# A change to a kernel

A Trainium2 kernel in Tile. Each change is traced through the code before it is run; then its result is given, and at the end why.

## The inputs

From the reference program:

~~~python
D_MODEL = 1024
BATCH = 1
SEQ = 512
DEPTH = 1
MIX_WIDTH = D_MODEL
MLSTM_WIDTH = MIX_WIDTH // 2
ATTN_WIDTH = MIX_WIDTH - MLSTM_WIDTH
MLSTM_HEADS = 4
MLSTM_HEAD_DIM = MLSTM_WIDTH // MLSTM_HEADS
MLSTM_QKV_BLOCK = 4
MLSTM_CONV = 5
MLSTM_CHUNK = 64
ATTN_HEAD_DIM = 64
ATTN_HEADS = ATTN_WIDTH // ATTN_HEAD_DIM
DILATED_PATTERNS = ((128, 1), (512, 4), (2048, 16))
ATTN_BLOCK = 64
REL_BUCKETS = 32
REL_MAX_DIST = 1024
N_EXPERTS = 16
EC_CAPACITY_FACTOR = 2
D_FF_EXPERT = 2 * D_MODEL
NORM_EPS = 1e-6
N_MOD = 6
PROJ_WIDTHS = (MLSTM_WIDTH, MLSTM_WIDTH, MLSTM_HEADS, MLSTM_HEADS, MLSTM_HEADS, MLSTM_HEADS,
               ATTN_WIDTH, ATTN_WIDTH, ATTN_WIDTH)
PROJ_TOTAL = sum(PROJ_WIDTHS)
DEPTH_2 = 2
N_META = 16
CHUNK = 128
PAD = (-N_META) % CHUNK
RET_HEADS = 4
RET_DK = 48
RET_DV = 96
RET_QK = RET_HEADS * RET_DK
RET_W = RET_HEADS * RET_DV
POOL_WINDOWS = (2, 4, 8, 16)
POOL_GROUP = 64
POOL_W = len(POOL_WINDOWS) * POOL_GROUP
FOX_HEADS = 6
FOX_DH = 64
def setup_inputs(seed=0):
    out = dict(first_inputs(seed))
    for name, value in second_inputs(seed + 1).items():
        if name != "x":
            out[name + "_2"] = value
    return out
def setup_inputs(seed=0):
    import zlib
    import numpy as np
    out = dict(_drawn_inputs(seed))
    spreads = {}
    factors = {'b_ada': 2.781,
     'norm1_g': 7.167,
     'conv_b': 5.921,
     'b_igate': 8.0,
     'mlstm_norm_g': 8.0,
     'mlstm_skip': 8.0,
     'q_norm_g': 8.0,
     'k_norm_g': 8.0,
     'rel_bias': 4.047,
     'norm2_g': 7.776,
     'b_router': 8.0,
     'ln_emb_g_2': 5.21,
     'ln_emb_b_2': 5.007,
     'ret_gn_g_2': 8.0,
     'ln1_g_2': 3.84,
     'ln1_b_2': 3.758,
     'ln2_g_2': 4.111,
     'ln2_b_2': 3.891}
    for name, (base, spread) in spreads.items():
        noise = np.random.default_rng([zlib.crc32(name.encode()), seed]).standard_normal(out[name].shape)
        drawn = base * np.exp(spread * noise) if base else spread * noise
        out[name] = jnp.asarray(drawn.astype(out[name].dtype))
    for name, factor in factors.items():
        out[name] = (out[name] * factor).astype(out[name].dtype)
    return out
~~~

## The kernel

This version passes the check below. Parts that the changes do not touch are left out, as marked.

~~~python
import math
from contextlib import ExitStack
import numpy as np
import concourse.bass as bass
import concourse.bacc as bacc
import concourse.tile as tile
from concourse import mybir
from concourse.bass_utils import run_bass_kernel_spmd
F32 = mybir.dt.float32
F32R = mybir.dt.float32r
AF = mybir.ActivationFunctionType
OP = mybir.AluOpType
AX = mybir.AxisListType
PSUM = bass.MemoryType.PSUM
DRAM = bass.MemoryType.DRAM
LNEXP = "natural_log_exp_and_others"
D = 1024
T = 512
KD = 8
L2 = 528
NE = 16
CAP = 64
FE = 2048
FF = 2816
NF = 22
STEP1 = 4.0
ALPHA = 4.0 ** 0.25
NEG = -1e30
def _fm(w):
    k, m = w.shape
    return np.ascontiguousarray(
        w.reshape(k // 128, 128, m // 128, 128).transpose(2, 1, 0, 3)).reshape(m // 128, 128, k)
def _padcols(w, groups, width):
    out = np.zeros((w.shape[0], len(groups) * width), np.float32)
    for i, (a, b) in enumerate(groups):
        out[:, i * width:i * width + b - a] = w[:, a:b]
    return out
def _col(v):
    v = np.asarray(v, np.float32).reshape(-1)
    return v.reshape(-1, 128).T
class _Cols:
    def __init__(self):
        self.at, self.parts, self.n = {}, [], 0
    def add(self, name, arr):
        full = np.zeros((128, arr.shape[1]), np.float32)
        full[:arr.shape[0]] = arr
        self.at[name] = (self.n, arr.shape[1])
        self.parts.append(full)
        self.n += arr.shape[1]
    def done(self):
        return np.ascontiguousarray(np.concatenate(self.parts, axis=1))
MIX_ORDER = [0, 1, 2, 3, 4, 7, 5, 8, 6, 9, 12, 13, 14, 15, 10, 11]
GATE_ROWS = {"if": 0, "ib": 32, "ff": 64, "fb": 96}
def _bucket_consts():
    d = np.arange(1024) - 511
    n = np.abs(d)
    half, exact = 16, 8
    lr = np.log(np.maximum(n, 1).astype(np.float32) / np.float32(exact)) / np.float32(math.log(1024 / exact))
    large = np.minimum(exact + (lr * (half - exact)).astype(np.int32), half - 1)
    b = np.where(d > 0, half, 0) + np.where(n < exact, n, large)
    oh = np.zeros((33, 1024), np.float32)
    oh[b, np.arange(1024)] = 1.0
    mult = (n <= 64).astype(int) + ((n <= 256) & (n % 4 == 0)) + (n % 16 == 0)
    oh[32] = np.where(mult > 0, np.log(np.maximum(mult, 1)), NEG)
    return oh
def _host(inp):
    a = {k: np.asarray(v) for k, v in inp.items()}
    A = {}
# ... lines 69 to 83 left out
    blk = np.zeros((128, 12, 128), np.float32)
# ... lines 85 to 93 left out
        A[n] = np.ascontiguousarray(
            a[s][0].reshape(NE, 8, 128, 4, 512).transpose(0, 3, 2, 1, 4)).reshape(NE * 4, 128, 4096)
# ... lines 96 to 136 left out
    c.add("qg", np.tile(a["q_norm_g"][0], 2)[:, None])
    c.add("kg", np.tile(a["k_norm_g"][0], 2)[:, None])
# ... lines 139 to 172 left out
    A["c_slot"] = np.concatenate([np.tile(np.arange(64.0), (128, 1)), (p % 64)[:, None]], axis=1).astype(np.float32)
# ... lines 174 to 189 left out
    for g in range(4):
        r = slice(64 * (g % 2), 64 * (g % 2) + 64)
        ic[r, g // 2, :16] = 1.0 / np.minimum(np.arange(16) + 1, win[g])
        ic[r, g // 2, 16] = 1.0 / win[g]
    A["c_icnt"] = ic
    return A, c.at
def _drain(g):
    for _ in g:
        pass
_END = object()
class _Job:
    def __init__(self, keys, prep, run):
        self.keys, self.prep, self.run, self.ready, self.open = keys, prep, run, None, 1
class _Stream:
    def __init__(self, ahead):
        self.ahead, self.jobs, self.cur, self.tails, self.now = ahead, [], None, [], 0.0
        self.done = set()
    def add(self, key, prep, run):
        self.jobs.append(_Job(key if isinstance(key, list) else [key], prep, run))
    def left(self):
        return bool(self.cur or self.jobs or self.tails)
    def prep(self, n=None):
        for j in self.jobs[:self.ahead if n is None else n]:
            if j.ready is None:
                j.ready = (j.prep(),)
    def tail(self, g, job=None):
        job = job or self.cur[0]
        w = next(g, None)
        if w is not None:
            job.open += 1
            self.tails.append((self.now + w, job, g))
    def _close(self, job):
        job.open -= 1
        if job.open == 0:
            self.done.update(job.keys)
    def _one(self):
        idle = not (self.cur or self.jobs)
        for t in list(self.tails):
            if idle or t[0] <= self.now:
                self.tails.remove(t)
                self.tail(t[2], t[1])
                self._close(t[1])
                return 0.0
        if self.cur is None:
            if not self.jobs:
                return 0.0
            self.prep(1)
            j = self.jobs.pop(0)
            self.cur = (j, j.run(j.ready[0]))
            self.prep(self.ahead - 1)
        c = next(self.cur[1], _END)
        if c is _END:
            j, self.cur = self.cur[0], None
            self._close(j)
            return 0.0
        if c is None:
            return None
        self.now += c
        return c
    def step(self, us):
        while us > 0 and self.left():
            c = self._one()
            if c is None:
                return
            us -= c
    def until(self, key):
        while key not in self.done:
            if not self.left():
                raise RuntimeError(f"no job {key}")
            self._one()
    def finish(self, keep=0):
        while self.cur or len(self.jobs) > keep or (self.tails and not keep):
            self._one()
    def weave(self, g, first, us):
        self.step(first)
        while self.left():
            next(g, None)
            self.step(us)
        _drain(g)
def _pipe(units):
    live = []
    while True:
        live = [u for u in live if next(u, _END) is not _END]
        u = next(units, None)
        if u is not None:
            next(u)
            live.append(u)
        if not live:
            return
        yield
class _K:
    def __init__(self, nc, tc, A, at, out, dbg=None):
        self.nc, self.tc, self.A, self.at, self.out = nc, tc, A, at, out
        self.dbg = dbg or {}
        self.flip = 0
    def col(self, name, i=0, n=1, p=128):
        o = self.at[name][0]
        return self.cols[:p, o + i:o + i + n]
    def lnexp(self):
        self.tc.keep_in_program_order(self.nc.scalar.preload_act_table_set(LNEXP))
    def dump(self, name, ap):
        if name in self.dbg:
            self.nc.sync.dma_start(self.dbg[name], ap)
    def split_w(self, w, n):
        nc = self.nc
        hi = self.spl.tile([128, 1024], F32R, name="whi", tag="whi", bufs=self.nspl)
        lo = self.spl.tile([128, 1024], F32R, name="wlo", tag="wlo", bufs=self.nspl)
        nc.scalar.activation(hi[:, :n], w, AF.Copy)
        nc.vector.tensor_sub(lo[:, :n], w, hi[:, :n].bitcast(F32))
        return hi, lo
    def split_x(self, hi, lo, src):
        nc = self.nc
        nc.scalar.activation(hi, src, AF.Copy)
        nc.vector.tensor_sub(lo, src, hi.bitcast(F32))
    def build(self):
        nc, tc, A = self.nc, self.tc, self.A
        with ExitStack() as ctx:
            self.cp = ctx.enter_context(self.pool("cp"))
            self.dr = ctx.enter_context(tc.tile_pool(name="dr", bufs=1, space=DRAM))
            self.h = self.cp.tile([128, KD, L2], F32, name="h")
# ... lines 310 to 320 left out
    def pool(self, name, **k):
        return self.tc.tile_pool(name=name, bufs=1, reuse_waits="tile", **k)
    def consts(self):
        nc, A = self.nc, self.A
        self.cols = self.cp.tile([128, A["cols"].shape[1]], F32, name="cols")
        nc.scalar.dma_start(self.cols, A["cols"])
        self.ident = self.cp.tile([128, 128], F32, name="ident")
        nc.scalar.dma_start(self.ident, A["c_ident"])
        self.ones = self.cp.tile([128, 128], F32, name="ones")
        nc.vector.memset(self.ones, 1.0)
        self.eps6 = self.cp.tile([128, 1], F32, name="eps6")
        nc.vector.memset(self.eps6, 1e-6)
        self.eps5 = self.cp.tile([128, 1], F32, name="eps5")
        nc.vector.memset(self.eps5, 1e-5)
        self.mod = self.cp.tile([128, 48], F32, name="mod")
        self.zero32 = self.cp.tile([128, 1], F32, name="zero")
        nc.vector.memset(self.zero32, 0.0)
    def rsqrt(self, r, x, scale, eps, c=1.0, tmp=None):
        nc = self.nc
        t = self.wk("rs")[:r.shape[0], :r.shape[1]] if tmp is None else tmp
        eps, ev = eps
        nc.scalar.activation(t, x, AF.Ln, bias=eps, scale=scale)
        nc.scalar.activation(r, t, AF.Exp, scale=-0.5)
        nc.scalar.activation(t, r, AF.Square)
        nc.vector.scalar_tensor_tensor(t, x, ev / scale, t, op0=OP.add, op1=OP.mult)
        nc.vector.tensor_scalar(t, t, -0.5 * scale * c, 1.5 * c, op0=OP.mult, op1=OP.add)
        nc.vector.tensor_mul(r, r, t)
    def affine(self, i, scale, g):
        self.nc.vector.scalar_tensor_tensor(self.am[:, 8 * i:8 * i + 8], self.mod[:, scale:scale + 8], 1.0, g,
                                            op0=OP.add, op1=OP.mult)
    def first_mixer(self, ctx, mid, keep):
        nc, A, h = self.nc, self.A, self.h
        ident, ones, mod = self.ident, self.ones, self.mod
        xs = lambda k: h[:, k, 16:L2]
        pool = lambda n, c=ctx, **k: c.enter_context(self.pool(n, **k))
        rp = pool("rr", keep)
        rr = rp.tile([128, 512], F32, name="rr")
        self.slot = rp.tile([128, 65], F32, name="slot")
        nc.scalar.dma_start(self.slot, A["c_slot"])
        wr = rp.tile([128, 8, 16], F32, name="wr")
        nc.scalar.dma_start(wr, A["wr"])
        self.br = rp.tile([16, 1], F32, name="br")
        nc.scalar.dma_start(self.br, A["br"])
        mix = self.h2 = pool("mix", mid).tile([128, 8, 512], F32, name="mix")
        am = self.am = self.cp.tile([128, 16], F32, name="am")
        self.rp, self.ringcols, self.rbufs = pool("rp1"), 2048, 4
# ... lines 367 to 370 left out
        inner = ExitStack()
        p1 = pool("p1", inner)
        self.pw, self.wkw, self.nwk = pool("pw1", inner), 512, 15
        pw = self.pw
        S = self.S = _Stream(2)
        wk, sps, dps = self.wk, self.sps, self.dps
        t8 = lambda name: p1.tile([128, 4, 520], F32, name=name, tag="t8", bufs=3)
        tsl = [slice(128 * t, 128 * t + 128) for t in range(4)]
        xn = [t8("xn0"), t8("xn1")]
        for j in range(2):
            nc.sync.dma_start(xn[j][:, :, :512], A["xT"][:, 4 * j:4 * j + 4])
        xnk = lambda k: xn[k // 4][:, k % 4, :512]
        blk = p1.tile([128, 12, 128], F32, name="blk")
        nc.scalar.dma_start(blk, A["blk"])
        trif = p1.tile([128, 2, 128], F32, name="trif")
        nc.scalar.dma_start(trif, A["c_trif"])
        blk64 = p1.tile([128, 128], F32, name="blk64")
        nc.scalar.dma_start(blk64, A["c_blk64"])
        sc = p1.tile([128, 8, 32], F32, name="sc")
        nc.vector.memset(sc, 0.0)
        sg = p1.tile([128, 8], F32, name="sgc")
        nc.scalar.activation(sg, self.col("c", 0, 8), AF.Sigmoid)
        nc.vector.tensor_mul(sc[:, :, 0], sg, self.col("c", 0, 8))
        def ada(n, spare=False):
            def prep():
                if spare:
                    w = mix.rearrange("p a b -> p (a b)")
                    ws = [w[:, :2048], w[:, 2048:]]
                else:
                    ws = [self.ring() for _ in range(2)]
                for half, w in enumerate(ws):
                    nc.sync.dma_start(w, A["wada"][n, :, 2048 * half:2048 * half + 2048])
                return ws
            def rest(ps):
                row = wk("adarow")
                nc.scalar.activation(row, ps, AF.Copy)
                yield 2.0
                pc = sps()
                for q in range(4):
                    nc.tensor.transpose(pc[:, tsl[q]], row[:, tsl[q]], ident)
                m = mod[:, 4 * n:4 * n + 4]
                nc.vector.tensor_reduce(m, pc.rearrange("p (q j c) -> p q j c", q=4, j=4)[:, :, :, 0], AX.X, OP.add)
                nc.vector.tensor_add(m, m, self.col("b_ada", 4 * n, 4))
            def run(ws):
                ps = dps()
                for half in range(2):
                    for j in range(4):
                        nc.tensor.matmul(ps[32 * j:32 * j + 32], sc[:, 4 * half + j], ws[half][:, 512 * j:512 * j + 512],
                                         start=(half == 0), stop=(half == 1))
                    yield 0.9
                S.tail(rest(ps))
            S.add(("ada", n), prep, run)
        for n in (0, 2, 1, 3):
            ada(n, n >= 2)
        S.prep()
        ss = self.ops()
        for k in range(8):
            sq = wk("sq")
            nc.scalar.activation(sq, xnk(k), AF.Square)
            nc.tensor.matmul(ss, ones, sq, start=(k == 0), stop=(k == 7))
        self.lnexp()
        r = wk("r")
        nc.scalar.activation(r, ss, AF.Ln, bias=self.eps6, scale=1.0 / D)
        nc.scalar.activation(r, r, AF.Exp, scale=-0.5)
        for k in range(8):
            nc.vector.tensor_mul(xnk(k), xnk(k), r)
        X = tuple(xp.tile([128, 8, 512], F32R, name="x" + p, tag="x" + p) for p in ("hi", "lo"))
        M = p1.tile([36, 512], F32, name="M")
        acol = p1.tile([128, 4, 36], F32, name="acol")
        gcol = p1.tile([128, 4, 36], F32, name="gcol")
        cache = {}
        def dense(m, ev, *a):
            def prep():
                c, j = divmod(m + 1, 2)
                if m == 0 or j == 0:
                    w = cache[c] = self.ring()
                    if m == 0:
                        nc.sync.dma_start(w[:, 1024:], A["win"][0])
                    else:
                        nc.sync.dma_start(w.rearrange("p (m c) -> p m c", m=2), A["win"][m:m + 2].rearrange("m p c -> p m c"))
                return self.split_w(cache[c][:, 1024 * j:1024 * j + 1024], 1024)
            def run(pc):
                ps = dps()
                yield from self.mmh(ps, slice(0, 512), [(pc, k, k, 128) for k in range(8)], X)
                S.tail(ev(ps, *a))
            S.add(("in", m), prep, run)
        def ev_gates(ps):
            G, f, af, lf, R2 = wk("G")[:36], wk("f")[:36], wk("af")[:36], wk("lf")[:36], wk("R2")[:100]
            nc.vector.tensor_scalar(G, ps[0:36], self.col("b_igate", p=36), None, op0=OP.add)
            nc.vector.tensor_scalar(f, ps[64:100], self.col("b_fgate", p=36), None, op0=OP.add)
            nc.vector.scalar_tensor_tensor(af, f, -1.0, f, op0=OP.mult, op1=OP.max)
            nc.scalar.activation(af, af, AF.Exp, scale=-1.0)
            nc.scalar.activation(af, af, AF.Ln, bias=1.0)
            nc.vector.scalar_tensor_tensor(lf, f, 0.0, af, op0=OP.min, op1=OP.subtract)
            nc.vector.memset(R2, 0.0)
            nc.vector.memset(M, 0.0)
            z = self.zero32
            for r, st in ((slice(0, 4), 1), (slice(32, 36), -1)):
                nc.vector.tensor_tensor_scan(f[r, ::st], lf[r, ::st], z[r].to_broadcast([4, 512]), 0.0, OP.add, OP.add)
                nc.vector.tensor_sub(R2[r], G[r], f[r])
                nc.vector.tensor_tensor_scan(M[r, ::st], R2[r, ::st], z[r].to_broadcast([4, 512]), 0.0, OP.max, OP.max)
                nc.vector.scalar_tensor_tensor(R2[64 + r.start:64 + r.stop], f[r], -1.0, M[r], op0=OP.mult, op1=OP.subtract)
            yield 14.0
            pt = sps()
            for t in range(4):
                nc.tensor.transpose(pt[:, 128 * t:128 * t + 100], R2[:, tsl[t]], ident[:100, :100])
            ptv = pt.rearrange("p (t c) -> p t c", t=4)
            nc.vector.tensor_copy(acol, ptv[:, :, 0:36])
            nc.vector.tensor_copy(gcol, ptv[:, :, 64:100])
# ... lines 480 to 484 left out
        vtv = vflat.rearrange("p (t g c) -> p t g c", t=4, g=4)
        def ev_xm(ps, i):
            nc.scalar.activation(xm[:, i, 2:514], ps, AF.Copy)
            cv, sv = wk("cv"), wk("sv")
            cw = lambda j: self.col("conv_w", 5 * i + j)
            nc.vector.tensor_scalar(cv, xm[:, i, 0:512], cw(0), self.col("conv_b", i), op0=OP.mult, op1=OP.add)
            for j in range(1, 5):
# ... lines 492 to 502 left out
        def ev_o(ps, i):
            nc.scalar.activation(mix[:, i], ps, AF.Sigmoid)
            return
            yield
# ... lines 507 to 522 left out
        def values(c):
            def prep():
                w = self.ring()
                nc.sync.dma_start(w, A["winv"][c])
                return [self.split_w(w[:, 1024 * j:1024 * j + 1024], 1024) for j in range(2)]
            def run(pcs):
                if "v" not in at:
                    at["v"] = t8("v")
                for t in range(4):
                    ps = dps()
                    for k in range(8):
                        a, b = pcs[k // 4]
                        o = slice(256 * (k % 4), 256 * (k % 4) + 256)
                        nc.tensor.matmul(ps[:, :256], X[0][:, k, tsl[t]], a[:, o], start=(k == 0), stop=False)
                        nc.tensor.matmul(ps[:, :256], X[0][:, k, tsl[t]], b[:, o], start=False, stop=False)
                        nc.tensor.matmul(ps[:, :256], X[1][:, k, tsl[t]], a[:, o], start=False, stop=(k == 7))
                        yield 0.32
                    nc.scalar.activation(at["v"][:, t, 256 * c:256 * c + 256], ps[:, :256], AF.Copy)
            S.add(("v", c), prep, run)
        rest = list(range(4, 12))
        def adas(n=1):
            for _ in range(n):
                if rest:
                    ada(rest.pop(0))
        bd = self.dr.tile([8, 1024], F32, name="bd")
        def relative(_):
            relb = p1.tile([33, 8], F32, name="relb")
            nc.scalar.dma_start(relb, A["relb"])
            for j in range(2):
                o = slice(512 * j, 512 * j + 512)
                bkt = wk("bkt")
                nc.scalar.dma_start(bkt[:33], A["c_bucket"][:, o])
                ps = sps()
                nc.tensor.matmul(ps[:8], relb, bkt[:33], start=True, stop=True)
                beta = wk("beta")
                nc.vector.tensor_copy(beta[:8], ps[:8])
                nc.scalar.dma_start(bd[:, o], beta[:8])
                yield 0.5
            strip(0)
        dense(0, ev_gates)
        for i in range(4):
            dense(1 + i, ev_xm, i)
            if i == 1:
                adas()
        S.add("rel", lambda: None, relative)
        for i in range(4):
            dense(5 + i, ev_o, i)
            if i % 2:
                adas()
        for i in range(4):
            dense(9 + 2 * i, ev_qk, i, "q")
            dense(10 + 2 * i, ev_qk, i, "k")
            adas()
            if i in (0, 2):
                values(i // 2)
        adas(16)
        for c in range(2):
            S.until(("ada", c))
            S.until(("ada", 2 + c))
            s = slice(4 * c, 4 * c + 4)
            nc.vector.scalar_tensor_tensor(am[:, s], mod[:, 8 + 4 * c:12 + 4 * c], 1.0, self.col("n1", 4 * c, 4), op0=OP.add, op1=OP.mult)
            for k in range(4 * c, 4 * c + 4):
                x = xnk(k)
# ... lines 586 to 590 left out
        def head(g):
            q, k = wk("mq"), wk("mk")
            ps = sps()
            nc.tensor.matmul(ps, blk[:, g], xc[:, g, :512], start=True, stop=True)
            nc.scalar.activation(q, ps, AF.Copy)
            ps = sps()
            nc.tensor.matmul(ps, blk[:, 4 + g], xc[:, g, :512], start=True, stop=True)
            nc.scalar.activation(k, ps, AF.Copy, scale=128 ** -0.5)
            qkh[g] = q, k, wk("hs"), pw.tile([128, 4], F32, name="ms", tag="ms", bufs=3)
        def rec_unit(g, t):
            q, k, hs, ms = qkh[g]
            mb = sps()[:, :256]
            for d in range(2):
                r = 32 * d + g
                nc.tensor.matmul(mb[:, tsl[d]], ident[0:36, r:r + 1].to_broadcast([36, 128]), M[:, tsl[t]], start=True, stop=True)
            ps = sps()
            for J in range(4):
                nc.tensor.matmul(ps[:, tsl[J]], k[:, tsl[J]], q[:, tsl[t]], start=True, stop=True)
            wt = pw.tile([128, 640], F32, name="wt", tag="wt", bufs=3)
            blks = [(0, J) for J in range(t + 1)] + [(1, J) for J in range(t, 4)]
            for n, (d, J) in enumerate(blks):
                if J == t:
                    r = 32 * d + g
                    nc.vector.scalar_tensor_tensor(wt[:, 128 * n:128 * n + 128], mb[:, tsl[d]], acol[:, J, r:r + 1], trif[:, d],
                                                   op0=OP.subtract, op1=OP.max)
            for n, (d, J) in enumerate(blks):
# ... lines 617 to 629 left out
            dn = pw.tile([128, 2], F32, name="dn", tag="dn", bufs=4)
# ... lines 631 to 655 left out
        def rec_units():
            self.lnexp()
            nc.scalar.activation(gcol, gcol, AF.Exp)
            head(0)
            for g in range(4):
                for t in range(4):
                    yield rec_unit(g, t)
                    if t == 2 and g < 3:
                        head(g + 1)
        po_ = {}
        strips = {}
        def strip(pr):
            if pr < 4 and pr not in strips:
                strips[pr] = []
                for hh in range(2):
                    s_ = pw.tile([128, 896], F32, name="strip", tag="strip", bufs=4)
                    b = bd[2 * pr + hh:2 * pr + hh + 1]
                    nc.scalar.dma_start(s_, bass.AP(tensor=b.tensor, offset=b.offset, ap=[[1, 128], [1, 896]]))
                    strips[pr].append(s_)
        def att_unit(pr, t):
# ... lines 676 to 680 left out
            for hh in range(2):
                lg, mx = wk("lg"), pw.tile([128, 4], F32, name="mx", tag="mx", bufs=8)
# ... lines 683 to 693 left out
            PT = []
# ... lines 695 to 717 left out
        def att_units():
            for pr in range(4):
                S.until(("in", 10 + 2 * pr))
                S.until(("v", pr // 2))
                for t in range(4):
                    if t == 1:
                        strip(pr + 1)
                    yield att_unit(pr, t)
        S.until(("in", 8))
        active = [_pipe(att_units()), _pipe(rec_units())]
        order, Y = [], None
        wraw = []
        halves = [slice(0, 256), slice(256, 512)]
        def wout(m, rs):
            def run(pc):
                ps = dps()
                n = slice(rs[0].start, rs[-1].stop)
                yield from self.mmh(ps, n, [(pc, k, k, 128) for k in range(8)], Y, order)
                for r in rs:
                    x = xs(m)[:, r]
                    nc.vector.scalar_tensor_tensor(x, ps[:, r.start - n.start:r.stop - n.start], mod[:, 16 + m:17 + m], x,
                                                   op0=OP.mult, op1=OP.add)
                    S.tail(square(m, r))
            S.add(("out", m), lambda: self.split_w(wraw[m // 2][:, 1024 * (m % 2):1024 * (m % 2) + 1024], 1024), run)
        def small():
            return sqp.tile([128, 256], F32, name="sq2", tag="sq2", bufs=2)
# ... lines 744 to 759 left out
        while active or (S.left() and Y is None):
# ... lines 761 to 764 left out
            if not S.left() and Y is None:
                Y = tuple(xp.tile([128, 8, 512], F32R, name="y" + p, tag="x" + p) for p in ("hi", "lo"))
# ... lines 767 to 791 left out
    def router(self, ctx):
        nc, A, h2, ident = self.nc, self.A, self.h2, self.ident
        self.dump("h2T", h2)
        p1 = ctx.enter_context(self.pool("q1"))
        sps = self.sps
        tsl = [slice(128 * t, 128 * t + 128) for t in range(4)]
        lgT = p1.tile([16, 512], F32, name="lgT")
# ... lines 799 to 803 left out
        af_ = p1.tile([128, 4, 16], F32, name="aff")
        m4 = p1.tile([128, 4], F32, name="m4")
# ... lines 806 to 814 left out
        self.aff = self.ep.tile([16, 512], F32, name="affT")
        self.posm = self.ep.tile([16, 512], F32, name="posm")
        wk = p1.tile([16, 512], F32, name="wk")
        nc.vector.tensor_copy(wk, pa[:16])
        nc.scalar.activation(self.aff, pa[:16], AF.Copy)
        tok = self.tok = self.ep.tile([128, 4, 1024], F32, name="tok")
# ... lines 821 to 826 left out
        m8 = p1.tile([16, 8], F32, name="m8")
# ... lines 828 to 830 left out
        sel = p1.tile([16, 512], F32, name="sel")
# ... lines 832 to 840 left out
        self.pos = self.ep.tile([128, 4, 16], F32, name="pos")
        nc.vector.tensor_copy(self.pos, pp[:, :64].rearrange("p (t e) -> p t e", t=4))
    def open_experts(self, keep):
        self.er = [keep.enter_context(self.pool("er", side="right"))]
    def experts(self, ctx):
        nc, tc, A = self.nc, self.tc, self.A
# ... lines 847 to 849 left out
        def load(name, i):
            i_ = self.turn % 8 >= 5
            self.turn += 1
            w = self.er[i_].tile([128, 4096], F32, name="ew", tag="ew", bufs=3 if i_ else 5)
            nc.sync.dma_start(w, A[name][i])
            return w
        xins = {}
        self.turn = 0
        def gather(p):
            xins[p] = pw.tile([128, 8, 128], F32, name="xin", bufs=2)
            oh = pw.tile([128, 4, 2, 64], F32, name="oh", bufs=1)
            nc.vector.tensor_tensor(oh, self.slot[:, None, None, :64].to_broadcast([128, 4, 2, 64]),
                                    self.pos[:, :, 2 * p:2 * p + 2, None].to_broadcast([128, 4, 2, 64]), op=OP.is_equal)
            for c in range(2):
                ps = pm.tile([128, 4, 128], F32, name="sc", bufs=2)
# ... lines 865 to 874 left out
        def up(e, n):
            wg, wu = load("wg", 4 * e + n), load("wu", 4 * e + n)
            ps = pm.tile([128, 512], F32, name="gu", bufs=2)
            for k in range(8):
                x = xins[e // 2][:, k, 64 * (e % 2):64 * (e % 2) + 64]
                o = slice(512 * k, 512 * k + 512)
                nc.tensor.matmul(ps[0:64], x, wg[:, o], start=(k == 0), stop=(k == 7))
                nc.tensor.matmul(ps[64:128], x, wu[:, o], start=(k == 0), stop=(k == 7))
            gu = pw.tile([128, 512], F32, name="gus", bufs=2)
            nc.scalar.activation(gu, ps, AF.Copy)
            return gu
        def down(e, n, gu, py):
            wd = load("wd", 4 * e + n)
            pt = pm.tile([128, 4, 128], F32, name="gt", bufs=1)
            for j in range(4):
                nc.tensor.transpose(pt[:, j], gu[:, 128 * j:128 * j + 128], ident)
            sg = pw.tile([128, 4, 64], F32, name="sg", bufs=2)
            nc.scalar.activation(sg, pt[:, :, 0:64], AF.Silu)
            hd = pw.tile([128, 4, 64], F32, name="hd", bufs=2)
# ... lines 894 to 900 left out
        def onehot(e):
            bc = lambda src: (ident[0:16, e:e + 1].to_broadcast([16, 128]), src)
            pa = pm.tile([128, 512], F32, name="bc", bufs=1)
            nc.tensor.matmul(pa, *bc(self.aff), start=True, stop=True)
            ab = pw.tile([128, 512], F32, name="ab", bufs=1)
            nc.scalar.activation(ab, pa, AF.Copy)
            pb = pm.tile([128, 512], F32, name="bc", bufs=1)
            nc.tensor.matmul(pb, *bc(self.posm), start=True, stop=True)
            og = ogs[e] = pw.tile([128, 512], F32, name="og", bufs=3)
            nc.vector.scalar_tensor_tensor(og, pb, self.slot[:, 64:65], ab, op0=OP.is_equal, op1=OP.mult)
        def scatter(es):
            for k in (0, 4, 1, 5, 2, 6, 3, 7):
                s = slice(64 * (k // 4), 64 * (k // 4) + 64)
                ps = pm.tile([128, 512], F32, name="sc", bufs=2)
                for i, e in enumerate(es):
                    nc.tensor.matmul(ps, ys[e][s, 128 * (k % 4):128 * (k % 4) + 128], ogs[e][s], start=(i == 0), stop=(i == len(es) - 1))
                nc.vector.scalar_tensor_tensor(h[:, k, 16:], ps, self.mod[:, 40 + k:41 + k], h[:, k, 16:], op0=OP.mult, op1=OP.add)
        def finish(e, py):
            y = ys[e] = pw.tile([128, 512], F32, name="y", bufs=3)
            nc.scalar.activation(y, py, AF.Copy)
            if e >= NE - 2:
                scatter([e])
            elif e % 2:
                scatter([e - 1, e])
        gather(0)
        prev, pys = None, {}
        for e, n in [(e, n) for e in range(NE) for n in range(4)] + [(None, None)]:
            gu = up(e, n) if e is not None else None
            if prev is not None:
                pe, pn, pg = prev
                if pn == 0:
                    pys[pe] = pm.tile([128, 512], F32, name="py", bufs=2)
# ... lines 933 to 941 left out
    def second(self, ctx):
        nc, tc, A = self.nc, self.tc, self.A
# ... lines 944 to 952 left out
        for n in ("c_perm", "c_tri", "c_gam", "c_ttri", "c_tsel", "c_icnt", "poolw"):
            self.cst[n] = self.xp.tile(list(A[n].shape), F32, name=n)
            nc.scalar.dma_start(self.cst[n], A[n])
        S = self.S = _Stream(2)
        R = self.halves(0)
# ... lines 958 to 960 left out
        X = self.xt("q", 8)
# ... lines 962 to 964 left out
        for l in range(2):
            t0 = 16 if l else 0
            R = self.halves(t0)
            M = self.mixer(l, X, ln)
# ... lines 969 to 977 left out
            X = Xn
            X, ln = self.ffn(l, X, R, ln)
        _drain(ln)
    def halves(self, t0):
        return [slice(t0, t0 + 256), slice(t0 + 256, L2)]
    def xt(self, n, k):
        return tuple(self.xp.tile([128, k, L2], F32R, name=n + p, tag=n + p) for p in ("hi", "lo"))
    def ring(self):
        return self.rp.tile([128, self.ringcols], F32, name="ring", tag="ring", bufs=self.rbufs)
    def dps(self):
        return self.pm.tile([128, 512], F32, name="d", tag="d", bufs=self.nps["d"])
    def sps(self):
        return self.pm.tile([128, 512], F32, name="s", tag="s", bufs=self.nps["s"])
    def ops(self):
        return self.pm.tile([128, 512], F32, name="o", tag="o", bufs=self.nps["o"])
    def wk(self, name="wk"):
        return self.pw.tile([128, self.wkw], F32, name=name, tag="wk", bufs=self.nwk)
    def mmh(self, ps, r, ks, X, order=None):
        nc = self.nc
        n = r.stop - r.start
        for i in range(len(ks)):
            while order is not None and len(order) <= i:
                yield None
            (hi, lo), j, k, p = ks[i if order is None else order[i]]
            a, b = hi[:p, 128 * j:128 * j + 128], lo[:p, 128 * j:128 * j + 128]
            nc.tensor.matmul(ps[:, :n], a, X[0][:p, k, r], start=(i == 0), stop=False)
            nc.tensor.matmul(ps[:, :n], a, X[1][:p, k, r], start=False, stop=False)
            nc.tensor.matmul(ps[:, :n], b, X[0][:p, k, r], start=False, stop=(i == len(ks) - 1))
            yield 3 * n / 2400.0
    def resid(self, m, r, ps, alpha):
        x = self.h[:, m, r]
        if alpha is None:
            self.nc.vector.tensor_add(x, x, ps)
        else:
            self.nc.vector.scalar_tensor_tensor(x, x, alpha, ps, op0=OP.mult, op1=OP.add)
# ... lines 1013 to 1028 left out
    def norm(self, g, b, r, X):
        nc, h = self.nc, self.h
        n = r.stop - r.start
        s1, s2 = self.stats[r.start]
        p1, p2 = self.sps()[:, :n], self.sps()[:, :n]
        nc.tensor.matmul(p1, self.ones, s1, start=True, stop=True)
        nc.tensor.matmul(p2, self.ones, s2, start=True, stop=True)
        mu, var = self.wk("mu")[:, :n], self.wk("var")[:, :n]
        nc.scalar.activation(mu, p1, AF.Copy, scale=1.0 / D)
        nc.scalar.activation(var, p1, AF.Square, scale=1.0 / D)
        nc.vector.scalar_tensor_tensor(var, p2, 1.0 / D, var, op0=OP.mult, op1=OP.subtract)
# ... lines 1040 to 1059 left out
    def wout(self, l, r, M):
        nc, A, S = self.nc, self.A, self.S
        order = [4, 5, 6, 7, 8, 0, 1, 2, 3]
        def job(m):
            def prep():
                w = self.ring()
                nc.sync.dma_start(w[:, :1152], A["wout2"][l, m])
                return [self.split_w(w[:, :1024], 1024), self.split_w(w[:, 1024:1152], 128)]
            def run(pcs):
                ps = self.dps()[:, :r.stop - r.start]
                yield from self.mmh(ps, r, [(pcs[k // 8], k % 8, k, 96 if k < 4 else 128) for k in order], M)
                self.resid(m, r, ps, ALPHA)
                self.stat(m, r)
            S.add(("wout", l, r.start, m), prep, run)
        for m in range(8):
            job(m)
    def mixer(self, l, X, ln):
        nc, A, cst, S = self.nc, self.A, self.cst, self.S
        ident, ones = self.ident, self.ones
        xp = self.xp
        R = self.halves(0)
        M = self.xt("p", 9)
# ... lines 1082 to 1085 left out
        def weights(m):
            c, j = divmod(MIX_ORDER.index(m), 2)
            if c not in cache:
                w = self.ring()
                nc.sync.dma_start(w.rearrange("p (m c) -> p m c", m=2), A["win2"][l, 2 * c:2 * c + 2].rearrange("m p c -> p m c"))
                cache[c] = w
            return self.split_w(cache[c][:, 1024 * j:1024 * j + 1024], 1024)
        def dense(ms, ev, between=None):
            def prep():
                return {m: weights(m) for m in ms}
            def run(pcs):
                for r in R:
                    for m in ms:
                        ps = self.dps()[:, :r.stop - r.start]
                        yield from self.mmh(ps, r, [(pcs[m], k, k, 128) for k in range(8)], X)
                        ev(m, ps, r)
                        if between:
                            between(m, r)
            S.add(ms, prep, run)
# ... lines 1105 to 1110 left out
        def ev_ret(m, ps, r):
            if r.start == 0:
                qk[m] = xp.tile([128, L2], F32, name="rqk", tag="rqk", bufs=4)
# ... lines 1114 to 1131 left out
        VT = self.h.rearrange("p a b -> p (a b)")[:, :3840].rearrange("p (t c) -> p t c", t=5)
        def values(c):
            def prep():
                w = self.ring()
                nc.sync.dma_start(w, A["winv2"][l, c])
                return [self.split_w(w[:, 1024 * j:1024 * j + 1024], 1024) for j in range(2)]
            def run(pcs):
                for t in range(5):
                    ps = self.dps()
                    n, ts = nt[t], tsl[t]
                    for k in range(8):
                        a, b = pcs[k // 4]
                        o = slice(256 * (k % 4), 256 * (k % 4) + 256)
                        nc.tensor.matmul(ps[:n, :256], X[0][:, k, ts], a[:, o], start=(k == 0), stop=False)
                        nc.tensor.matmul(ps[:n, :256], X[0][:, k, ts], b[:, o], start=False, stop=False)
                        nc.tensor.matmul(ps[:n, :256], X[1][:, k, ts], a[:, o], start=False, stop=(k == 7))
                        yield 0.32
                    nc.scalar.activation(VT[:n, t, 256 * c:256 * c + 256], ps[:n, :256], AF.Copy)
            S.add(("v", c), prep, run)
        graw = {}
        def ev_gate(m, ps, r):
            if r.start == 0:
                graw[m - 12] = self.wk("graw")[:96, :L2]
            nc.scalar.activation(graw[m - 12][:, r], ps[:96], AF.Copy)
        fqk = {}
        def ev_fox(m, ps, r):
            if r.start == 0:
                fqk[m] = xp.tile([128, L2], F32, name="fqk", tag="fqk", bufs=6)
            nc.scalar.activation(fqk[m][:, r], ps, AF.Copy, scale=0.125 if m < 7 else 1.0)
        ubs = {}
        def ev_pool(m, ps, r):
            if r.start == 0:
                ubs[m] = self.wk("ub")
                nc.gpsimd.memset(ubs[m][:, 0:16], 0.0)
            nc.scalar.activation(ubs[m][:, 16 + r.start:16 + r.stop], ps, AF.Copy)
        def pool(i):
            ub = ubs[10 + i]
            ic = cst["c_icnt"]
            prev, sums = ub, []
            for step in ((1, 2) if i == 0 else (1, 2, 4, 8)):
                s_ = self.wk("ws")
                nc.vector.tensor_add(s_[:, 2 * step:], prev[:, 2 * step:], prev[:, step:544 - step])
                sums.append(s_)
                prev = s_
            y = self.wk("wy")
            for half, s_ in ((0, sums[-2]), (1, sums[-1])):
                r = slice(64 * half, 64 * half + 64)
                nc.vector.scalar_tensor_tensor(y[r, 16:L2], s_[r, 32:544], ic[r, i, 16:17], ub[r, 32:544], op0=OP.mult, op1=OP.subtract)
                nc.vector.tensor_mul(y[r, :16], s_[r, 16:32], ic[r, i, :16])
                nc.vector.tensor_sub(y[r, :16], y[r, :16], ub[r, 16:32])
            yield
            for r in R:
                ps = self.sps()[:, :r.stop - r.start]
                nc.tensor.matmul(ps, cst["poolw"][:, 2 * l + i], y[:, r], start=True, stop=True)
                t = self.wk("pl")[:, :r.stop - r.start]
                nc.scalar.activation(t, ps, AF.Copy, scale=self.col(f"ps{l}", i))
                self.split_x(M[0][:, 4 + i, r], M[1][:, 4 + i, r], t)
            yield
# ... lines 1190 to 1203 left out
        xtail = self.pw.tile([96, 64], F32, name="gt", tag="gt")
# ... lines 1205 to 1249 left out
        def ret_gate(hd, x):
            S.until(12 + hd)
            y = graw[hd]
            nc.scalar.activation(y, y, AF.Silu)
            self.lnexp()
            g = self.col(f"gn{l}", hd, p=96)
            nc.vector.scalar_tensor_tensor(y[:, :512], x, g, y[:, :512], op0=OP.mult, op1=OP.mult)
            nc.vector.scalar_tensor_tensor(y[:, 512:], xtail[:, 16 * hd:16 * hd + 16], g, y[:, 512:], op0=OP.mult, op1=OP.mult)
            self.split_x(M[0][:96, hd], M[1][:96, hd], y)
# ... lines 1259 to 1277 left out
        def softmax(lgs, mxs):
            for mx in mxs:
                nc.vector.tensor_scalar(mx[:, 1:2], mx[:, 0:1], -1.0, None, op0=OP.mult)
            for lg, mx in zip(lgs, mxs):
                nc.scalar.activation(lg, lg, AF.Exp, bias=mx[:, 1:2], accum_out=mx[:, 2:3])
            for lg, mx in zip(lgs, mxs):
                nc.vector.reciprocal(mx[:, 3:4], mx[:, 2:3])
                nc.vector.tensor_scalar(lg, lg, mx[:, 3:4], None, op0=OP.mult)
        def small():
            return self.pw.tile([128, 4], F32, name="mx", tag="mx", bufs=8)
        def cbcast(sel, n):
            cb = self.wk("cb")[:n, :L2]
            for r in R:
                pc = self.sps()[:n, :r.stop - r.start]
                nc.tensor.matmul(pc, sel, cum[:, r], start=True, stop=True)
                nc.scalar.activation(cb[:, r], pc, AF.Copy)
            return cb
        foxo, foxcb = {}, {}
        def unit(pr, i):
# ... lines 1297 to 1312 left out
            PT = []
# ... lines 1314 to 1402 left out
        def pooling():
            for i in range(2):
                S.until(10 + i)
                yield from pool(i)
        first = [True]
        def between(m, r):
            if first[0]:
                first[0] = False
                _drain(ln)
# ... lines 1412 to 1444 left out
    def ffn(self, l, X, R, ln):
        nc, A, S = self.nc, self.A, self.S
        parts = [(0, 8), (8, 15), (15, 22)]
        def up(f, f0, H, between):
            def prep():
                w = self.ring()
                nc.sync.dma_start(w.rearrange("p (m c) -> p m c", m=2), A["w13"][l, f].rearrange("m p c -> p m c"))
                return [self.split_w(w[:, 1024 * j:1024 * j + 1024], 1024) for j in range(2)]
            def run(pcs):
                for r in R:
                    n = r.stop - r.start
                    pab = []
                    for j in range(2):
                        ps = (self.dps() if j else self.sps())[:, :n]
                        yield from self.mmh(ps, r, [(pcs[j], k, k, 128) for k in range(8)], X)
                        pab.append(ps)
                        if between:
                            between()
                    s = self.wk("fs")[:, :n]
                    nc.scalar.activation(s, pab[0], AF.Silu)
                    nc.vector.tensor_mul(s, s, pab[1])
                    self.split_x(H[0][:, f - f0, r], H[1][:, f - f0, r], s)
            S.add(("up", l, f), prep, run)
        def down(m, f0, f1, H, rs, pi):
            nk = f1 - f0
            def prep():
                w = self.ring()
                nc.sync.dma_start(w[:, :128 * nk], A["w2"][l, m, :, 128 * f0:128 * f1])
                return self.split_w(w[:, :128 * nk], 128 * nk)
            def run(pc):
                for r in rs:
                    ps = self.dps()[:, :r.stop - r.start]
                    yield from self.mmh(ps, r, [(pc, k, k, 128) for k in range(nk)], H)
                    self.resid(m, r, ps, None if pi else ALPHA)
                    if pi == len(parts) - 1:
                        self.stat(m, r)
            S.add(("down", l, pi, rs[0].start, m), prep, run)
        done = [False]
        def between():
            if not done[0]:
                done[0] = True
                _drain(ln)
        for pi, (f0, f1) in enumerate(parts):
            H = self.xt("p", 9)
# ... lines 1489 to 1503 left out
def _build(nc, tc, A, at, out, dbg=None):
    _K(nc, tc, A, at, out, dbg).build()
def kernel(**inputs):
    arrays, at = _host(inputs)
    nc = bacc.Bacc("TRN2", target_bir_lowering=False, num_devices=1)
    A = {k: nc.dram_tensor(f"in_{k}", v.shape, mybir.dt.from_np(v.dtype), kind="ExternalInput").ap()
         for k, v in arrays.items()}
    out = nc.dram_tensor("out_0", (128, KD, T), F32, kind="ExternalOutput").ap()
    with tile.TileContext(nc) as tc:
        _build(nc, tc, A, at, out)
    r = run_bass_kernel_spmd(nc, [{f"in_{k}": v for k, v in arrays.items()}], core_ids=[0])
    o = r.results[0]["out_0"]
    return np.ascontiguousarray(o.transpose(2, 1, 0)).reshape(1, T, D)
~~~

## The check

Each version is built for the chip and then run in the instruction-level simulator with its race detector on. The run must end, and the outputs must be finite and agree with the reference within bounds. A version can fail by a data race, a semaphore race, a deadlock, NaN or inf, wrong values, a read of memory that it has not written, or a refusal by the build. The simulator fills memory that was never written with NaN and refuses most reads of bytes that still belong to an earlier tile. Tile gives a tile its slot at its first write; tiles of one tag take their slots in the order in which the code first writes them, while other ready work may be reordered; a deadlock over slots is found when the kernel is built.

## Change 1, to the kernel above

~~~diff
--- before.py
+++ after.py
@@ -218,6 +218,10 @@
         if w is not None:
             job.open += 1
             self.tails.append((self.now + w, job, g))
+    def _tail(self, t):
+        self.tails.remove(t)
+        self.tail(t[2], t[1])
+        self._close(t[1])
     def _close(self, job):
         job.open -= 1
         if job.open == 0:
@@ -226,9 +230,7 @@
         idle = not (self.cur or self.jobs)
         for t in list(self.tails):
             if idle or t[0] <= self.now:
-                self.tails.remove(t)
-                self.tail(t[2], t[1])
-                self._close(t[1])
+                self._tail(t)
                 return 0.0
         if self.cur is None:
             if not self.jobs:
@@ -252,11 +254,15 @@
             if c is None:
                 return
             us -= c
-    def until(self, key):
+    def until(self, key, flush=False):
         while key not in self.done:
             if not self.left():
                 raise RuntimeError(f"no job {key}")
-            self._one()
+            t = next((t for t in self.tails if key in t[1].keys), None) if flush and self.cur is None else None
+            if t:
+                self._tail(t)
+            else:
+                self._one()
     def finish(self, keep=0):
         while self.cur or len(self.jobs) > keep or (self.tails and not keep):
             self._one()
@@ -356,11 +362,8 @@
         rp = pool("rr", keep)
         rr = rp.tile([128, 512], F32, name="rr")
         self.slot = rp.tile([128, 65], F32, name="slot")
-        nc.scalar.dma_start(self.slot, A["c_slot"])
         wr = rp.tile([128, 8, 16], F32, name="wr")
-        nc.scalar.dma_start(wr, A["wr"])
         self.br = rp.tile([16, 1], F32, name="br")
-        nc.scalar.dma_start(self.br, A["br"])
         mix = self.h2 = pool("mix", mid).tile([128, 8, 512], F32, name="mix")
         am = self.am = self.cp.tile([128, 16], F32, name="am")
         self.rp, self.ringcols, self.rbufs = pool("rp1"), 2048, 4
@@ -381,16 +384,10 @@
             nc.sync.dma_start(xn[j][:, :, :512], A["xT"][:, 4 * j:4 * j + 4])
         xnk = lambda k: xn[k // 4][:, k % 4, :512]
         blk = p1.tile([128, 12, 128], F32, name="blk")
-        nc.scalar.dma_start(blk, A["blk"])
         trif = p1.tile([128, 2, 128], F32, name="trif")
-        nc.scalar.dma_start(trif, A["c_trif"])
         blk64 = p1.tile([128, 128], F32, name="blk64")
-        nc.scalar.dma_start(blk64, A["c_blk64"])
         sc = p1.tile([128, 8, 32], F32, name="sc")
         nc.vector.memset(sc, 0.0)
-        sg = p1.tile([128, 8], F32, name="sgc")
-        nc.scalar.activation(sg, self.col("c", 0, 8), AF.Sigmoid)
-        nc.vector.tensor_mul(sc[:, :, 0], sg, self.col("c", 0, 8))
         def ada(n, spare=False):
             def prep():
                 if spare:
@@ -412,7 +409,7 @@
                 nc.vector.tensor_reduce(m, pc.rearrange("p (q j c) -> p q j c", q=4, j=4)[:, :, :, 0], AX.X, OP.add)
                 nc.vector.tensor_add(m, m, self.col("b_ada", 4 * n, 4))
             def run(ws):
-                ps = dps()
+                ps = sps()
                 for half in range(2):
                     for j in range(4):
                         nc.tensor.matmul(ps[32 * j:32 * j + 32], sc[:, 4 * half + j], ws[half][:, 512 * j:512 * j + 512],
@@ -420,14 +417,18 @@
                     yield 0.9
                 S.tail(rest(ps))
             S.add(("ada", n), prep, run)
-        for n in (0, 2, 1, 3):
-            ada(n, n >= 2)
+        ada(0)
+        ada(2, True)
         S.prep()
         ss = self.ops()
         for k in range(8):
             sq = wk("sq")
             nc.scalar.activation(sq, xnk(k), AF.Square)
             nc.tensor.matmul(ss, ones, sq, start=(k == 0), stop=(k == 7))
+            if k == 3:
+                sg = p1.tile([128, 8], F32, name="sgc")
+                nc.scalar.activation(sg, self.col("c", 0, 8), AF.Sigmoid)
+                nc.vector.tensor_mul(sc[:, :, 0], sg, self.col("c", 0, 8))
         self.lnexp()
         r = wk("r")
         nc.scalar.activation(r, ss, AF.Ln, bias=self.eps6, scale=1.0 / D)
@@ -446,6 +447,8 @@
                     w = cache[c] = self.ring()
                     if m == 0:
                         nc.sync.dma_start(w[:, 1024:], A["win"][0])
+                        for x, n in ((blk, "blk"), (trif, "c_trif"), (blk64, "c_blk64"), (self.slot, "c_slot"), (wr, "wr"), (self.br, "br")):
+                            nc.scalar.dma_start(x, A[n])
                     else:
                         nc.sync.dma_start(w.rearrange("p (m c) -> p m c", m=2), A["win"][m:m + 2].rearrange("m p c -> p m c"))
                 return self.split_w(cache[c][:, 1024 * j:1024 * j + 1024], 1024)
@@ -453,7 +456,20 @@
                 ps = dps()
                 yield from self.mmh(ps, slice(0, 512), [(pc, k, k, 128) for k in range(8)], X)
                 S.tail(ev(ps, *a))
-            S.add(("in", m), prep, run)
+            if m > 1:
+                S.add(("in", m), prep, run)
+                return
+            def run1(pc):
+                state.extend([pc, dps()])
+                yield from self.mmh(state[1], slice(0, 512), [(pc, k, k, 128) for k in range(4)], X, part=0)
+            def run2(_):
+                pc, ps = state
+                yield from self.mmh(ps, slice(0, 512), [(pc, k, k, 128) for k in range(4, 8)], X, part=1)
+                S.tail(ev(ps, *a))
+            state = []
+            S.add(("in1", m), prep, run1)
+            late.append(lambda: S.add(("in", m), lambda: None, run2))
+        late = []
         def ev_gates(ps):
             G, f, af, lf, R2 = wk("G")[:36], wk("f")[:36], wk("af")[:36], wk("lf")[:36], wk("R2")[:100]
             nc.vector.tensor_scalar(G, ps[0:36], self.col("b_igate", p=36), None, op0=OP.add)
@@ -560,7 +576,12 @@
                 yield 0.5
             strip(0)
         dense(0, ev_gates)
-        for i in range(4):
+        dense(1, ev_xm, 0)
+        ada(1)
+        ada(3, True)
+        for f in late:
+            f()
+        for i in range(1, 4):
             dense(1 + i, ev_xm, i)
             if i == 1:
                 adas()
@@ -577,8 +598,8 @@
                 values(i // 2)
         adas(16)
         for c in range(2):
-            S.until(("ada", c))
-            S.until(("ada", 2 + c))
+            S.until(("ada", c), True)
+            S.until(("ada", 2 + c), True)
             s = slice(4 * c, 4 * c + 4)
             nc.vector.scalar_tensor_tensor(am[:, s], mod[:, 8 + 4 * c:12 + 4 * c], 1.0, self.col("n1", 4 * c, 4), op0=OP.add, op1=OP.mult)
             for k in range(4 * c, 4 * c + 4):
@@ -992,7 +1013,7 @@
         return self.pm.tile([128, 512], F32, name="o", tag="o", bufs=self.nps["o"])
     def wk(self, name="wk"):
         return self.pw.tile([128, self.wkw], F32, name=name, tag="wk", bufs=self.nwk)
-    def mmh(self, ps, r, ks, X, order=None):
+    def mmh(self, ps, r, ks, X, order=None, part=None):
         nc = self.nc
         n = r.stop - r.start
         for i in range(len(ks)):
@@ -1000,9 +1021,9 @@
                 yield None
             (hi, lo), j, k, p = ks[i if order is None else order[i]]
             a, b = hi[:p, 128 * j:128 * j + 128], lo[:p, 128 * j:128 * j + 128]
-            nc.tensor.matmul(ps[:, :n], a, X[0][:p, k, r], start=(i == 0), stop=False)
+            nc.tensor.matmul(ps[:, :n], a, X[0][:p, k, r], start=(i == 0 and part != 1), stop=False)
             nc.tensor.matmul(ps[:, :n], a, X[1][:p, k, r], start=False, stop=False)
-            nc.tensor.matmul(ps[:, :n], b, X[0][:p, k, r], start=False, stop=(i == len(ks) - 1))
+            nc.tensor.matmul(ps[:, :n], b, X[0][:p, k, r], start=False, stop=(i == len(ks) - 1 and part != 0))
             yield 3 * n / 2400.0
     def resid(self, m, r, ps, alpha):
         x = self.h[:, m, r]
~~~

### Trace

1. Hunks, roughly in the diff's order.
 - `_tail` is factored out of `_one`, with the same three statements.
 - `until(key, flush=False)` gains an early run of a tail whose job carries the key, only when `self.cur is None`.
 - The scalar-queue loads of `slot`, `wr`, `br`, `blk`, `trif` and `blk64` leave their old places and appear in `dense` prep for `m == 0`.
 - `sg` and the write of `sc[:, :, 0]` move into the square loop at `k == 3`.
 - `ada.run` takes its bank from tag `s` instead of `d`.
 - Only `ada(0)` and `ada(2, True)` are queued first. `ada(1)` and `ada(3, True)` follow two half jobs.
 - `dense` for m = 0, 1 is split into `run1` (k 0..3) and `run2` (k 4..7), with one `d` bank open across the two.
 - `mmh` gains `part`, which alters the start and stop flags.
 - The two `until` calls for the ada jobs get `True`.

2. The queue by hand. The jobs are ada0, ada2, in1-0, in1-1, ada1, ada3, in0, in1, in2, ada4, in3, and so on. `S.prep()` runs while only two jobs exist, so it prepares ada0 (two rings) and ada2 (`mix`), as `ahead` is 2. The later `S.add` calls append behind them.

3. Can a half job read X before it is written? `until(("ada", 0), True)` pops ada0. Its run ends with `S.tail(rest(ps))`, so `open` is 2 and then 1. With `cur` None, the matching tail is found and `_tail` resumes `rest` past `yield 2.0`. It emits the transposes, the reduce and the add, returns, and `open` falls to 0, so the key is in `done`. `until(("ada", 2), True)` does the same for ada2. in1-0 is only prepared meanwhile (ring, split), which does not touch X. The loop then modulates k 0..3. The body at 586 to 590 is left out, but the bounds `range(4 * c, 4 * c + 4)` are printed. Only `until(("ada", 1), True)` starts in1-0, whose k list is `range(4)`. `mmh` reads `X[0][:p, k, r]` for k 0..3 only. The old order would have spent further jobs waiting for a tail's time; the flush line closes that here.

4. Are k 4..7 written before `run2`? While `until(("ada", 1))` and `until(("ada", 3))` run, the jobs used are in1-0, in1-1, ada1 and ada3. When ada3 ends, `cur` is None and its tail matches, so it is flushed before `_one` could pop in0. Could an earlier tail be due and end the loop differently? `_one` would run at most that one tail and return; the jobs stay. Thus in0 is popped after the c = 1 modulation is emitted.

5. Accumulation flags. In part 0, i = 0 has `start` true, and i = 3 has `stop` false from `part != 0`. In part 1, i = 0 has `start` false, and i = 3 has `stop` true. This makes 24 matmuls with one start and one stop. Weight index j = k is 4..7 in part 1, so columns 512..1023 of the split weight are read, which is right. The Trainium skill's PSUM page says a second `first_mm` in the same bank and quadrant clears an open group's bits. Does any other group enter that bank while it is open? in1-0 and in1-1 take separate `d` tiles, ada1 and ada3 take `s` tiles, and the tile stays live until the evacuation reads it. No other group opens there.

6. Could tag `d` starve? Two `d` banks are open at once: in1-0 and in1-1. No other `dps()` comes before in0 and in1, because ada moved to `sps`. The next call is in2, popped after both groups have been finished; in0's `ev_gates` reads `ps[0:36]` and `ps[64:100]` before its first yield, so its bank frees without any later tile. Two slots suffice; the value of `nps["d"]` is in lines left out. For tag `s`, each ada's `ps` is read into `row` before `pc` is first written, so even one slot would move forward.

7. Could the held splits be overwritten? in1-0 and in1-1 keep their `whi`/`wlo` pairs across ada1 and ada3. Those two call no `split_w`; in0 and in1 prepare with `lambda: None`. The next split is in2's, made when in1 is popped, after in0's matmuls are emitted. At most three pairs are involved, with the oldest already consumed. `values` needs two pairs at once besides what the next job prepares, so the tag is not a single slot. `nspl` itself is left out.

8. Rings, four slots. ada0 takes two. in1-0 takes one (`cache[0]`). in1-1 takes one (`cache[1]`, `win[1:3]`). ada1 takes two when in1-1 is popped, after ada0's matmuls. ada4 takes two, prepared when in2 is popped. Is the second half of `cache[1]` still needed then? in2's split (c = 1, j = 1) was emitted when in1 was popped, before that, so no cyclic wait arises.

9. `mix` as spare. ada3's DMA is prepared when ada1 is popped. ada2's matmuls are already emitted, so the write-after-read is tracked. ada3's reads end before `ev_o` writes `mix` in job in5.

10. Moved loads. The six DMAs are emitted in prep of in1-0, during `until(("ada", 2))`. Readers such as `blk` in `head`, `trif` in `rec_unit` and `slot` in `gather` are later. The bodies that read `blk64`, `wr` and `br` are left out in part, but the first jobs emitted before the loads are ada0 and ada2, and neither uses any. `wr`, `blk` and the rest are bound in `first_mixer`; `x, n` are local to `prep`, and `n` hides nothing there. Each destination is the same tile as before, fully loaded from the same array. m = 0 is prepared once, so each load occurs once.

11. `sc`. The memset precedes, column 0 is written at k = 3, and the first matmul reading `sc` is in ada0's run, entered only from `until`. `self.lnexp()` follows the sigmoid in the code, where the written order is Square, Sigmoid, Square, then Ln. The other set loads that these activations need are placed by the compiler, by the skill's ScalarE page.

12. Python names. `late` is assigned before the first `dense` call. `state` is bound before `run1` runs. `dense` itself contains no yield, so its `return` is ordinary. Each `late` lambda keeps its own `m`, `run2`. `("in", 0)` and `("in", 1)` still enter `done`; rel and the later keys are unchanged. `range(1, 4)` adds m = 2, 3, 4, so no m is lost or doubled.

13. Forecast. No step leads to a failure. The riskiest access is the second-half matmul into a `d` bank left open across two ada jobs. It is closed by `start=(i == 0 and part != 1)` together with `ps = sps()` in `ada`. The remaining doubt is the unseen slot counts.

Verdict before the run: it passes the check (chance of passing: 88 in 100).

### Result

The version passed the check.

## Why change 1 passed

A near version read memory that it had not written, or went out of bounds:

~~~text
RuntimeError: Attempt to read data for sbuf tensor xhi_162 (id: 38) accessed memory that's uninitialized
~~~

From that version to this one:

~~~diff
--- before.py
+++ after.py
@@ -219,4 +219,8 @@
             job.open += 1
             self.tails.append((self.now + w, job, g))
+    def _tail(self, t):
+        self.tails.remove(t)
+        self.tail(t[2], t[1])
+        self._close(t[1])
     def _close(self, job):
         job.open -= 1
@@ -227,7 +231,5 @@
         for t in list(self.tails):
             if idle or t[0] <= self.now:
-                self.tails.remove(t)
-                self.tail(t[2], t[1])
-                self._close(t[1])
+                self._tail(t)
                 return 0.0
         if self.cur is None:
@@ -253,9 +255,13 @@
                 return
             us -= c
-    def until(self, key):
+    def until(self, key, flush=False):
         while key not in self.done:
             if not self.left():
                 raise RuntimeError(f"no job {key}")
-            self._one()
+            t = next((t for t in self.tails if key in t[1].keys), None) if flush and self.cur is None else None
+            if t:
+                self._tail(t)
+            else:
+                self._one()
     def finish(self, keep=0):
         while self.cur or len(self.jobs) > keep or (self.tails and not keep):
@@ -593,6 +599,6 @@
         adas(16)
         for c in range(2):
-            S.until(("ada", c))
-            S.until(("ada", 2 + c))
+            S.until(("ada", c), True)
+            S.until(("ada", 2 + c), True)
             s = slice(4 * c, 4 * c + 4)
             nc.vector.scalar_tensor_tensor(am[:, s], mod[:, 8 + 4 * c:12 + 4 * c], 1.0, self.col("n1", 4 * c, 4), op0=OP.add, op1=OP.mult)
~~~

The easiest break is in emission order. `run1` reads `X[0][:p, k, r]` for k 0 to 3, and the loop after `S.until(("ada", 2 + c), True)` must prepare those first; its body is partly left out.

An ada job adds 0.9 twice, then queues `rest` for 2.0 later. By the code's clock ada0 ends at 1.8, so its tail is due at 3.8. In the near version `until(("ada", 0))` can only call `_one`. The tail is not due at 1.8, so ada2 is popped and ends at 3.6. That is still before 3.8, so in1-0 is popped and its first `mmh` step emits matmuls on X while the caller still waits to write it. The message names `xhi_162`, matching the tile name `"x" + p` with `hi`, as uninitialized; the exact matmul is likely that k = 0 one.

Here `flush and self.cur is None` finds the tail whose job carries the key, and `self._tail(t)` finishes it at once. ada0 and ada2 close with in1-0 only prepared; ada1 and ada3 close before in0, which reads k 4 to 7. The rule comes from the code, with the message as confirmation: a wait by key must not pop a job whose input the waiting code writes next.

On a chip. No chip run of this version is shown, and a pass in the simulator leaves that open.

The trace in hindsight. The forecast was right. Steps 3 and 4 decided it: the flushed tail closes the key before in1-0, and later in0, is popped. Step 13 named the half-open `d` bank as riskiest, while the near run broke at the order closed in step 3.

Step 10 is false in "the first jobs emitted before the loads are ada0 and ada2": `_one` calls `self.prep(self.ahead - 1)` before the first `next(self.cur[1], _END)`, so ada2's matmuls come after the loads; only ada0's run precedes them. The conclusion stands.

Steps 6 and 7 rested on unseen `nps["d"]` and `nspl`, and step 3 on the left-out loop body; the pass settles these for the build and simulator only.

To carry over. When a consumer job is queued behind jobs with delayed tails, run the queue's clock by hand and check that waiting for a key cannot pop the consumer before the waiting code emits the writes it needs.
